# A change to a kernel

A Trainium2 kernel in Tile. Each change is traced through the code before it is run; then its result is given, and at the end why.

## The inputs

From the reference program:

~~~python
D_MODEL = 1024
BATCH = 1
SEQ = 1024
DEPTH = 2
CTX_LEN = 256
GRID_W = 64
NORM_EPS = 1e-6
D_MIX = D_MODEL
RG_WIDTH = D_MIX // 4
SSD_WIDTH = D_MIX // 4
DA_WIDTH = D_MIX - RG_WIDTH - SSD_WIDTH
RG_HEADS = 4
RG_BLOCK = RG_WIDTH // RG_HEADS
RG_CONV = 4
RG_C = 8.0
SSD_HEADDIM = 64
SSD_HEADS = SSD_WIDTH // SSD_HEADDIM
SSD_GROUPS = 2
SSD_STATE = 64
SSD_CONV = 4
SSD_CHUNK = 128
SSD_XBC = SSD_WIDTH + 2 * SSD_GROUPS * SSD_STATE
DA_HEADS = 4
DA_HEAD_DIM = DA_WIDTH // (2 * DA_HEADS)
DA_V_DIM = 2 * DA_HEAD_DIM
ROPE_BASE = 10000.0
Q_BLOCK = 128
D_FF = ((8 * D_MODEL + 3 * 256 - 1) // (3 * 256)) * 256
IN_SIZES = (RG_WIDTH, RG_WIDTH, SSD_WIDTH, SSD_XBC, 2 * SSD_HEADS, DA_WIDTH, DA_WIDTH, DA_HEADS * DA_V_DIM)
D_IN = sum(IN_SIZES)
IN_OFFSETS = tuple(int(v) for v in np.cumsum(IN_SIZES)[:-1])
kernel_name = "hybrid_rglru_ssd_diffattn_dit_block"
F32 = jnp.float32
~~~

The reference program's inputs, by name, type and shape:

~~~text
x: float32 [1, 1024, 1024]
c: float32 [1, 1024]
ctx: float32 [1, 256, 1024]
c_ctx: float32 [1024]
w_mod: float32 [2, 1024, 6144]
b_mod: float32 [2, 6144]
norm1_g: float32 [2, 1024]
w_in: float32 [2, 1024, 2824]
rg_conv_w: float32 [2, 4, 256]
rg_conv_b: float32 [2, 256]
rg_w_a: float32 [2, 2, 4, 64, 64]
rg_b_a: float32 [2, 2, 256]
rg_w_x: float32 [2, 2, 4, 64, 64]
rg_b_x: float32 [2, 2, 256]
rg_lambda: float32 [2, 2, 256]
ssd_conv_w: float32 [2, 4, 512]
ssd_conv_b: float32 [2, 512]
ssd_dt_bias: float32 [2, 2, 4]
ssd_a_log: float32 [2, 2, 4]
ssd_d: float32 [2, 4]
ssd_norm_g: float32 [2, 256]
da_lambda: float32 [2, 4, 64]
da_subln_g: float32 [2, 128]
w_out: float32 [2, 1024, 1024]
norm2_g: float32 [2, 1024]
w_gate: float32 [2, 1024, 2816]
w_up: float32 [2, 1024, 2816]
w_down: float32 [2, 2816, 1024]
final_norm_g: float32 [1024]
~~~

## The kernel

This version passes the check below. Parts that the changes do not touch are left out, as marked.

~~~python
import math
from contextlib import ExitStack
import concourse.bass as bass
import concourse.tile as tile
from concourse import mybir
from concourse._compat import with_exitstack
F32 = mybir.dt.float32
F32R = mybir.dt.float32r
AF = mybir.ActivationFunctionType
ALU = mybir.AluOpType
AX = mybir.AxisListType
P = 128
DM = 1024
KD = 8
NCX = 256
NLAT = 1024
T = NCX + NLAT
DEPTH = 2
# ... lines 19 to 25 stand in the diff
GAP = 3
LAT0 = NCX + GAP
PADW = NCX + GAP + NLAT + GAP
CVW = NCX + GAP + NLAT
SEGS = ((0, 0, 256), (256, LAT0, 512), (768, LAT0 + 512, 512))
R_BMOD, R_N1, R_N2, R_RCW, R_RCB, R_RBA, R_RBX, R_RLAM = 0, 48, 56, 64, 72, 74, 78, 82
R_SCW, R_SCB, R_SNG, R_SUB, NROW = 86, 102, 106, 108, 109
@with_exitstack
def kernel_body(ctx: ExitStack, tc: tile.TileContext, I, out, dbg=None):
    nc = tc.nc
    sy = nc.sync
# ... lines 37 to 40 left out
    const = ctx.enter_context(tc.tile_pool(name="const", bufs=1))
    wp = ctx.enter_context(tc.tile_pool(name="wp", bufs=1))
    tmp = ctx.enter_context(tc.tile_pool(name="tmp", bufs=6))
    uid = [0]
    def nm(s):
        uid[0] += 1
        return f"{s}{uid[0]}"
    def open_pool(name, bufs=1, space=None):
        kw = {} if space is None else {"space": space}
        return tc.alloc_tile_pool(name=nm(name), bufs=bufs, reuse_waits="tile", **kw)
    PS = [None]
    def open_banks(n):
        PS[0] = open_pool("ps", n, bass.MemoryType.PSUM)
    def close_banks():
        PS[0].release()
    def bank(shape):
        return PS[0].tile(shape, F32, tag="b", name=nm("b"))
    def t2k(shape, dt=F32):
        return tmp.tile(shape, dt, tag="t", name=nm("t"))
    def mm3(o, wh, wl, xh, xl, first, last):
        pe.matmul(o, wh, xh, start=first, stop=False)
        pe.matmul(o, wh, xl, start=False, stop=False)
        pe.matmul(o, wl, xh, start=False, stop=last)
    rr = {}
    def turn(key, seq):
        rr[key] = rr.get(key, -1) + 1
        return seq[rr[key] % len(seq)]
    def split(hi, lo, src, lo_eng=None):
# ... lines 69 to 75 stand in the diff
                    break
                need -= got
    def run(gen):
        for _ in gen:
            pass
    def chain(*gens):
        for g in gens:
            yield from g
# ... lines 84 to 133 stand in the diff
    oh = const.tile([P, 2, P], F32, name="oh")
    ones = const.tile([P, P], F32, name="ones")
    epsc = const.tile([P, 1], F32, name="epsc")
    dve.memset(oh, 0.0)
    dve.memset(oh[:, 0, 0:64], 1.0)
    dve.memset(oh[:, 1, 64:128], 1.0)
    dve.memset(ones, 1.0)
    dve.memset(epsc, EPS)
    act.copy(gtr, M_GT)
    act.copy(ltr, M_LT)
    act.copy(ohr, oh)
    prmT, bc8, dsk, nlam = [], [], [], []
    for l in range(DEPTH):
# ... lines 147 to 153 stand in the diff
        rows(R_RCW, I["rg_conv_w"][l].rearrange("j (r p) -> (j r) p", p=P))
        rows(R_RCB, I["rg_conv_b"][l].rearrange("(r p) -> r p", p=P))
        rows(R_RBA, I["rg_b_a"][l].rearrange("j (r p) -> (j r) p", p=P))
        rows(R_RBX, I["rg_b_x"][l].rearrange("j (r p) -> (j r) p", p=P))
        rows(R_RLAM, I["rg_lambda"][l].rearrange("j (r p) -> (j r) p", p=P))
        rows(R_SCW, I["ssd_conv_w"][l].rearrange("j (r p) -> (j r) p", p=P))
        rows(R_SCB, I["ssd_conv_b"][l].rearrange("(r p) -> r p", p=P))
        rows(R_SNG, I["ssd_norm_g"][l].rearrange("(r p) -> r p", p=P))
        rows(R_SUB, I["da_subln_g"][l].rearrange("(r p) -> r p", p=P))
        ps = bank([P, P])
        pe.transpose(ps[:, 0:NROW], pr, ident[0:NROW, 0:NROW])
        t = const.tile([P, NROW], F32, name=nm("prm"))
# ... lines 166 to 184 stand in the diff
        dve.tensor_tensor(pr2[:, 1, :], lv[:, 2, :], lv[:, 3, :], ALU.mult)
        dve.tensor_reduce(lw[:, 0:2], pr2, AX.X, ALU.add)
        act.activation(lw[:, 0:2], lw[:, 0:2], AF.Exp)
        dve.tensor_tensor(lw[:, 2:3], lw[:, 1:2], lw[:, 0:1], ALU.subtract)
        dve.tensor_scalar(lw[:, 3:4], lw[:, 2:3], -lam_init, None, ALU.add)
        nlam.append(lw[:, 3:4])
    def softplus(dst, x, shape):
        e, s, s2, q = (t2k(shape) for _ in range(4))
        dve.scalar_tensor_tensor(e, x, -1.0, x, ALU.mult, ALU.max)
        act.activation(e, e, AF.Exp, scale=-1.0)
        dve.tensor_scalar(s, e, 2.0, None, ALU.add)
# ... lines 196 to 199 left out
        for i in (15, 13, 11, 9, 7, 5, 3):
            dve.scalar_tensor_tensor(q, q, 1.0 / i, s2, ALU.add, ALU.mult)
        dve.scalar_tensor_tensor(q, q, 1.0, s, ALU.add, ALU.mult)
        dve.tensor_scalar(q, q, 2.0, None, ALU.mult)
        dve.scalar_tensor_tensor(dst, x, 0.0, q, ALU.max, ALU.add)
    par = []
    for l in range(DEPTH):
        t = prmT[l]
        d = {}
        half = const.tile([P, NROW], F32, name=nm("hf"))
        dve.tensor_scalar(half, t, 0.5, None, ALU.mult)
        d["half"] = half
        ca = const.tile([P, 2, 4], F32, name=nm("ca"))
        nl = t2k([P, 4])
        dve.tensor_scalar(nl, t[:, R_RLAM:R_RLAM + 4], -1.0, None, ALU.mult)
        softplus(ca[:, 0, :], nl, [P, 4])
        dve.tensor_scalar(ca[:, 1, :], ca[:, 0, :], 4.0, None, ALU.mult)
        dve.tensor_scalar(ca[:, 0, :], ca[:, 0, :], -4.0, None, ALU.mult)
        d["ca"] = ca
        lam_init = 0.8 - 0.6 * math.exp(-0.3 * l)
        gs = const.tile([P, 1], F32, name=nm("gs"))
        dve.tensor_scalar(gs, t[:, R_SUB:R_SUB + 1], 1.0 - lam_init, None, ALU.mult)
# ... lines 222 to 230 stand in the diff
    dve.tensor_copy(cx, cps)
    cth = t2k([P, 16])
    act.activation(cth, cx, AF.Tanh, scale=0.5)
    dve.scalar_tensor_tensor(cth, cth, 1.0, cx, ALU.add, ALU.mult)
    dve.memset(cst, 0.0)
    for v in range(2):
        dve.tensor_scalar(cst[:, :, v:v + 1].rearrange("p k o -> p (k o)"), cth[:, 8 * v:8 * v + 8], 0.5, None, ALU.mult)
# ... lines 238 to 249 stand in the diff
        for j in range(4):
            pe.matmul(ps[32 * j:32 * j + 32, :], cst[:, k, :], raw[:, j, :],
                      start=(k == 0), stop=(k == KD - 1), tile_position=(0, 32 * j))
        if k < KD - 1:
            return
        sb = t2k([P, 256])
        act.copy(sb, ps)
        pt = bank([P, 2, P])
        for s in range(2):
            pe.transpose(pt[:, s, :], sb[:, P * s:P * s + P], ident)
        ptv = pt.rearrange("p s (j r) -> p j s r", r=32)
        bv = prmT[l][:, R_BMOD:R_BMOD + 48].rearrange("p (a q s) -> p a q s", q=2, s=2)[:, 4 * g:4 * g + 4, half, :]
        for v in range(2):
            mv = modT[l][:, v, :].rearrange("p (a q s) -> p a q s", q=2, s=2)[:, 4 * g:4 * g + 4, half, :]
            dve.tensor_tensor(mv, ptv[:, :, :, v], bv, ALU.add)
            if half == 1 and g == 0:
# ... lines 266 to 273 stand in the diff
    def dram(shape, name):
        return tc.dram_tile(shape, F32, name=nm(name))
    def norm_add(acc, h, b, d):
        s0, n = BLK[b]
        if d == 0:
            act.activation(acc, h[:, d, s0:s0 + n], AF.Square)
        else:
# ... lines 281 to 309 stand in the diff
    def new_x(xp, b):
        n = BLK[b][1]
        return (xp.tile([P, KD, n], F32R, tag="xh" + b, name=nm("xh")),
                xp.tile([P, KD, n], F32R, tag="xl" + b, name=nm("xl")))
    def proj(w, X, b):
        n = BLK[b][1]
# ... lines 316 to 328 stand in the diff
    def silu2(dst, ps):
# ... lines 330 to 358 stand in the diff
        for fp in range(NF // 2):
            for fi in range(2):
                wcol(I["w_gate"][l], (2 * fp + fi) * P)
                wcol(I["w_up"][l], (2 * fp + fi) * P)
# ... lines 363 to 396 stand in the diff
        half = par[l]["half"]
        ca = par[l]["ca"]
        ob = "ab" if last else "cab"
        mixD = [dram([P, T], "mix") for _ in range(8)]
        qD = [dram([P, T], "q") for _ in range(4)]
        kD = [dram([P, T], "k") for _ in range(4)]
        vD = dram([T, 512], "v")
# ... lines 404 to 411 stand in the diff
            dtp[n_] = dtpool.tile(s_, F32, name=nm("dt" + n_))
        adhr = dtpool.tile([P, 10, 8], F32R, name=nm("adhr"))
# ... lines 414 to 420 stand in the diff
            pool.memset(pad[:, PADW - 1:PADW], 0.0)
            def evac(b, ps):
                s0, n = BLK[b]
# ... lines 424 to 430 stand in the diff
                then(cv)
# ... lines 432 to 438 stand in the diff
            def evac(b, ps):
                s0, n = BLK[b]
                o = s0 if b == "c" else s0 + GAP
                act.activation(G[:, o:o + n], ps, AF.Gelu_apprx_tanh)
            return unit(X, ob, evac)
        def xbc_unit(c4):
            def then(cv):
                t = rgt("ct")
                act.activation(t, cv, AF.Tanh)
                dve.scalar_tensor_tensor(t, t, 1.0, cv, ALU.add, ALU.mult)
                sy.dma_start(xbcD[:, c4, 0:NCX], t[:, 0:NCX])
                sy.dma_start(xbcD[:, c4, NCX:T], t[:, LAT0:CVW])
            return conv_unit(lambda j: R_SCW + 4 * j + c4, R_SCB + c4, half, then)
        def z_unit(c2):
            def evac(b, ps):
                s0, n = BLK[b]
                zt = t2k([P, n])
                silu2(zt, ps)
                sy.dma_start(zD[:, c2, s0:s0 + n], zt)
            return unit(X, ob, evac)
        def rglru(ch):
            xc = RGS["x", ch]
            G = RGS["g", ch]
            bd = {}
            for d in range(2):
                for wi, wn in enumerate(("rg_w_a", "rg_w_x")):
                    t = rg.tile([P, P], F32, name=nm("bd"), tag=f"bd{d}{wi}")
                    pool.memset(t, 0.0)
                    for hh in range(2):
                        sy.dma_start(t[64 * hh:64 * hh + 64, 64 * hh:64 * hh + 64], I[wn][l, d, 2 * ch + hh])
                    bd[d, wi] = t
            H = []
            yield 4
            for d in range(2):
                R, IX, A, Q = rgt("R"), rgt("I"), rgt("A"), rgt("Q")
                pool.memset(R[:, NCX:LAT0], 0.0)
                pool.memset(IX[:, NCX:LAT0], 0.0)
                for wi, dst, rb in ((0, R, R_RBA), (1, IX, R_RBX)):
                    for _, o, n in SEGS:
                        ps = bank([P, n])
                        pe.matmul(ps, bd[d, wi], xc[:, o:o + n], start=True, stop=True)
                        act.activation(dst[:, o:o + n], ps, AF.Tanh, scale=0.5, bias=half[:, rb + 2 * d + ch:rb + 2 * d + ch + 1])
                cc = 2 * d + ch
                yield 2.5
                act.activation(A, R, AF.Exp, scale=ca[:, 0, cc:cc + 1], bias=ca[:, 0, cc:cc + 1])
                act.activation(R, R, AF.Tanh, scale=ca[:, 1, cc:cc + 1], bias=ca[:, 1, cc:cc + 1])
                pool.tensor_tensor(Q, A, A, ALU.mult)
                yield 2.5
                dve.scalar_tensor_tensor(IX, IX, 1.0, xc, ALU.add, ALU.mult)
                yield 2.5
                dve.scalar_tensor_tensor(Q, Q, 1.0, R, ALU.add, ALU.mult)
# ... lines 490 to 496 stand in the diff
                yield 2.5
                dve.tensor_tensor_scan(rev(hd[:, LAT0:CVW]), rev(A[:, LAT0:CVW]), rev(IX[:, LAT0:CVW]), he, ALU.mult, ALU.add)
                H.append(hd)
                yield 2.5
            for s0, o, n in ((0, 0, NCX), (NCX, LAT0, NLAT)):
                if last and s0 == 0:
                    continue
                pool.tensor_tensor(H[0][:, o:o + n], H[0][:, o:o + n], H[1][:, o:o + n], ALU.add)
                pool.tensor_tensor(H[0][:, o:o + n], H[0][:, o:o + n], G[:, o:o + n], ALU.mult)
# ... lines 506 to 521 stand in the diff
        run(rgg_unit(0))
        def lazy(*fs):
            for f in fs:
                yield from f()
        weave(rglru(0), f1 := lazy(*[(lambda c=c: xbc_unit(c)) for c in (2, 3, 0, 1)]))
# ... lines 527 to 533 stand in the diff
            def st(shape, tag, bufs=1, dt=F32, p=sp):
                return p.tile(shape, dt, tag=tag, name=nm(tag), bufs=bufs)
            dve.tensor_tensor(dtraw, dtraw, bc8[l][:, 0:1, :].to_broadcast([P, 10, 8]), ALU.add)
            softplus(dtv.rearrange("p j c -> p (j c)"), dtraw.rearrange("p j c -> p (j c)"), [P, 80])
            dve.tensor_tensor(adt, dtv, bc8[l][:, 1:2, :].to_broadcast([P, 10, 8]), ALU.mult)
            act.copy(adhr, adt)
            act.copy(adh, adhr.bitcast(F32))
            dve.tensor_tensor(adl, adt, adh, ALU.subtract)
            yield 5
            pw = bank([P, 2, 10, 4])
# ... lines 544 to 548 left out
            pd = bank([P, 10, 4])
# ... lines 550 to 556 left out
            def load_x(j):
                XIN[j] = st([P, 4, P], "xin", 4)
                sy.dma_start(XIN[j], xbcD[:, :, j * P:(j + 1) * P])
            def x_tok(j, n):
                ps = bank([P, n, P])
                for i in range(n):
                    pe.transpose(ps[:, i, :], XIN[j][:, i, :], ident)
                XT[j] = st([P, n, P], "xt", 3)
                act.copy(XT[j], ps)
# ... lines 566 to 681 left out
            def b4(j):
# ... lines 683 to 686 left out
                act.activation(rs, np_, AF.Ln, scale=1.0 / P, bias=epsc)
                act.activation(rs, rs, AF.Exp, scale=-0.5)
                for g in range(2):
                    dve.scalar_tensor_tensor(y[:, g, :], y[:, g, :], pt[:, R_SNG + g:R_SNG + g + 1], rs[:, g, :], ALU.mult, ALU.mult)
                    sy.dma_start(mixD[2 + g][:, j * P:(j + 1) * P], y[:, g, :])
            b0(js[0])
            for it in range(nj + 3):
# ... lines 694 to 699 left out
                yield 2.6
# ... lines 701 to 704 left out
                yield 2.6
            pb.release()
        def qk_unit(hd, isq):
            dst = (qD if isq else kD)[hd]
            def evac(b, ps):
                s0, n = BLK[b]
                y = t2k([P, n])
                if b == "c":
                    act.copy(y, ps)
                else:
                    o = s0 - NCX
                    rt = t2k([P, n])
                    dve.stream_shuffle(rt, ps, [i ^ 16 for i in range(32)])
                    dve.tensor_tensor(y, ps, cosT[:, o:o + n], ALU.mult)
# ... lines 719 to 730 stand in the diff
        sinT = rope.tile([P, NLAT], F32, name=nm("sin"))
        sy.dma_start(cosT, I["k_rope"][:, 0, :])
# ... lines 733 to 739 stand in the diff
        rope.release()
        dtpool.release()
        xp.release()
        close_banks()
        at = open_pool("att")
        sps = open_pool("sps", 2, bass.MemoryType.PSUM)
        open_banks(2)
        def att(shape, tag, bufs=1, dt=F32):
            return at.tile(shape, dt, tag=tag, name=nm(tag), bufs=bufs)
        HD = {}
        def prep(hd):
            q0 = NCX if last else 0
            def load_k():
                kr = att([P, 2, T], "raw")
                src = kD[hd].rearrange("(c p) t -> p c t", p=64)
                sy.dma_start(kr[0:64], src)
# ... lines 756 to 762 stand in the diff
                sy.dma_start(qr[0:64, :, q0:T], src)
                sy.dma_start(qr[64:128, :, q0:T], src)
                vt = att([P, 10, P], "v", 2)
                sy.dma_start(vt, vD[:, hd * P:(hd + 1) * P].rearrange("(j p) d -> p j d", p=P))
# ... lines 767 to 774 stand in the diff
        U = {}
        def nkey(qb):
            return NCX if qb == 0 else T
        def qk(i, c):
            hd, qb, qt = units[i]
            D = HD[hd]
# ... lines 781 to 783 left out
            for k0 in range(0, nk, 512):
                n = min(512, nk - k0)
                pe.matmul(s[:, k0:k0 + n], D["qs"][:, c, tq:tq + P], D["kh"][:, c, k0:k0 + n], start=True, stop=False)
                pe.matmul(s[:, k0:k0 + n], D["qs"][:, c, tq:tq + P], D["kl"][:, c, k0:k0 + n], start=False, stop=True)
# ... lines 788 to 790 left out
            dve.tensor_reduce(u["m"][:, c:c + 1], s, AX.X, ALU.max, negate=True)
            p = att([P, nk], "p", 6)
            act.activation(p, s, AF.Exp, bias=u["m"][:, c:c + 1], accum_out=u["l"][:, c:c + 1])
            u["p"].append(p)
        def combine(i):
# ... lines 796 to 800 left out
            dve.scalar_tensor_tensor(p0, p0, u["l"][:, 0:1], p1, ALU.mult, ALU.add)
        def trans(i, g):
            hd, qb, qt = units[i]
# ... lines 804 to 814 left out
        def pv(i, part):
            hd, qb, _ = units[i]
# ... lines 817 to 828 left out
        def subln(i):
            hd, qb, _ = units[i]
# ... lines 831 to 871 left out
        xp = open_pool("x")
        hf = open_pool("hf")
        h = hf.tile([P, KD, T], F32, name=nm("h"))
        ACC = {}
# ... lines 876 to 884 left out
        def outproj(b, mx):
            s0, n = BLK[b]
            ACC[b] = None
            acc = None
            for d in range(KD):
                w = W.get()
                ps = proj(w, mx, b)
                dve.scalar_tensor_tensor(h[:, d, s0:s0 + n], ps, sect(l, 2, b, d), h[:, d, s0:s0 + n], ALU.mult, ALU.add)
                if acc is None:
                    acc = ACC[b] = new_acc(b)
                norm_add(acc, h, b, d)
                yield ptime(b)
        X2 = {}
        pend = None
        for b in ob:
            mx = load_mix(b)
            g = outproj(b, mx)
            if pend is not None:
                next(g)
                weave(pend, g)
            run(g)
            X2[b] = new_x(xp, b)
            pend = norm2(l, h, b, X2[b], ACC[b])
        hid = {}
        def gate_up(fi, blks):
            wg, wu = W.get(), W.get()
            for b in blks:
                s0, n = BLK[b]
                g = proj(wg, X2, b)
                u = proj(wu, X2, b)
                s = t2k([P, n])
                silu2(s, g)
                dve.scalar_tensor_tensor(s, s, 0.5, u, ALU.mult, ALU.mult)
                hh = hf.tile([P, n], F32R, tag=f"hh{fi}{b}", name=nm("hh"))
# ... lines 919 to 929 stand in the diff
                dve.scalar_tensor_tensor(h[:, d, s0:s0 + n], ps, sect(l, 5, b, d), h[:, d, s0:s0 + n], ALU.mult, ALU.add)
                if acc:
                    if d == 0:
                        ACC[b] = new_acc(b)
                    norm_add(ACC[b], h, b, d)
                yield ptime(b) / 4
        for fp in range(NF // 2):
            end = fp == NF // 2 - 1
            for fi in range(2):
                g = gate_up(fi, ob)
                if pend is not None:
                    early = [next(g) for _ in range(len(ob) - 1)] if False else None
                    weave(pend, g_lim(g, len(ob) - 1))
                    pend = None
                run(g)
            wd = [W.get(), W.get()]
            if not end:
                for b in ob:
                    run(down(b, wd))
            elif not last:
                X = {}
                for b in ob:
                    g = down(b, wd, True)
                    if pend is not None:
                        weave(pend, g)
                    run(g)
                    X[b] = new_x(xp, b)
                    if b == "c":
                        preload(LN_EXP)
                    pend = norm1(1, h, b, X[b], ACC[b])
# ... lines 960 to 968 stand in the diff
    gr = wp.tile([P, DM], F32, tag="raw", name=nm("gr"), bufs=RAWB)
    sy.dma_start(gr, I["final_norm_g"].partition_broadcast(P))
    for j in range(2, 10):
        ps2 = []
        ss = t2k([P, 4])
        for q in range(2):
            ps = bank([P, 4, P])
            for i in range(4):
                pe.transpose(ps[:, i, :], h[:, 4 * q + i, j * P:(j + 1) * P], ident)
            junk = t2k([P, 512])
            act.activation(junk, ps.rearrange("p a b -> p (a b)"), AF.Square, accum_out=ss[:, q:q + 1])
            ps2.append(ps)
        dve.tensor_tensor(ss[:, 2:3], ss[:, 0:1], ss[:, 1:2], ALU.add)
        act.activation(ss[:, 3:4], ss[:, 2:3], AF.Sqrt, scale=1.0 / DM, bias=epsc)
        dve.reciprocal(ss[:, 3:4], ss[:, 3:4])
        o = wp.tile([P, DM], F32, tag="hi" if j % 2 else "lo", name=nm("fo"), bufs=SPLB)
# ... lines 985 to 987 left out
        sy.dma_start(out[0, (j - 2) * P:(j - 1) * P, :], o)
    hf.release()
    xp.release()
    close_banks()
def g_lim(g, n):
    for _ in range(n):
        yield next(g)
_INS = ['x', 'c', 'ctx', 'c_ctx', 'w_mod', 'b_mod', 'norm1_g', 'w_in', 'rg_conv_w', 'rg_conv_b', 'rg_w_a', 'rg_b_a',
        'rg_w_x', 'rg_b_x', 'rg_lambda', 'ssd_conv_w', 'ssd_conv_b', 'ssd_dt_bias', 'ssd_a_log', 'ssd_d',
        'ssd_norm_g', 'da_lambda', 'da_subln_g', 'w_out', 'norm2_g', 'w_gate', 'w_up', 'w_down', 'final_norm_g']
def _shape_constants():
# ... lines 999 to 1003 left out
    half = 32
# ... lines 1005 to 1032 left out
~~~

## The check

Each version is built for the chip and then run in the instruction-level simulator with its race detector on. The run must end, and the outputs must be finite and agree with the reference within bounds. A version can fail by a data race, a semaphore race, a deadlock, NaN or inf, wrong values, a read of memory that it has not written, or a refusal by the build. The simulator fills memory that was never written with NaN and refuses most reads of bytes that still belong to an earlier tile. Tile gives a tile its slot at its first write; tiles of one tag take their slots in the order in which the code first writes them, while other ready work may be reordered; a deadlock over slots is found when the kernel is built.

## Change 1, to the kernel above

~~~diff
--- before.py
+++ after.py
@@ -19,7 +19,7 @@
 DFF = 2816
 NF = DFF // P
 EPS = 1e-6
-RAWB, SPLB = 2, 4
+RAWB, SPLB, ADAB = 2, 3, 2
 BLK = {"c": (0, 256), "a": (256, 512), "b": (768, 512)}
 C_RGX, C_RGG, C_Z, C_XBC, C_DT, C_Q, C_K, C_V = 0, 256, 512, 768, 1280, 1288, 1800, 2312
 LN_EXP = "natural_log_exp_and_others"
@@ -69,7 +69,9 @@
         act.copy(hi, src)
         (lo_eng or dve).tensor_tensor(lo, src, hi.bitcast(F32), ALU.subtract)
     def weave(dep, fill):
-        for need in dep:
+        need = 0
+        for more in dep:
+            need += more
             while need > 0:
                 got = next(fill, None)
                 if got is None:
@@ -84,50 +86,70 @@
     class Weights:
         def __init__(self):
             self.specs, self.raw, self.out = [], {}, {}
-            self.i = self.nd = self.ns = self.held = 0
-        def add(self, parts, shape, eng=None, raw=False):
-            self.specs.append((parts, shape, eng, raw))
+            self.i = self.nd = self.ns = 0
+        def add(self, parts, shape, eng=None, scale=None):
+            self.specs.append((parts, shape, eng, scale))
         def dma(self):
-            while self.nd < len(self.specs) and self.held < RAWB:
-                parts, shape, _, _ = self.specs[self.nd]
+            while self.nd < len(self.specs) and self.nd < self.ns + RAWB:
+                parts, shape = self.specs[self.nd][:2]
                 t = wp.tile(shape, F32, tag="raw", name=nm("wr"), bufs=RAWB)
                 for dst, src in parts:
                     sy.dma_start(t if dst is None else t[dst], src)
                 self.raw[self.nd] = t
                 self.nd += 1
-                self.held += 1
         def prepare(self, upto):
             while self.ns < min(upto, len(self.specs)):
                 self.dma()
-                _, shape, eng, raw = self.specs[self.ns]
+                _, shape, eng, scale = self.specs[self.ns]
                 t = self.raw.pop(self.ns)
-                if raw:
-                    self.out[self.ns] = t
+                hi = wp.tile(shape, F32R, tag="hi", name=nm("wh"), bufs=SPLB)
+                lo = wp.tile(shape, F32R, tag="lo", name=nm("wl"), bufs=SPLB)
+                if scale is None:
+                    split(hi, lo, t, turn("w", (dve, dve, pool)) if eng is None else eng)
                 else:
-                    hi = wp.tile(shape, F32R, tag="hi", name=nm("wh"), bufs=SPLB)
-                    lo = wp.tile(shape, F32R, tag="lo", name=nm("wl"), bufs=SPLB)
-                    split(hi, lo, t, turn("w", (dve, dve, pool)) if eng is None else eng)
-                    self.out[self.ns] = (hi, lo)
-                    self.held -= 1
+                    act.activation(hi, t, AF.Copy, scale=scale)
+                    dve.scalar_tensor_tensor(lo, t, scale, hi.bitcast(F32), ALU.mult, ALU.subtract)
+                self.out[self.ns] = (hi, lo)
                 self.ns += 1
             self.dma()
         def get(self):
-            if self.i and self.specs[self.i - 1][3]:
-                self.held -= 1
-            self.prepare(self.i + 2)
+            self.prepare(self.i + 1)
             self.i += 1
             return self.out.pop(self.i - 1)
+        def ahead(self, n=1):
+            self.prepare(self.i + n)
     W = Weights()
     def cols(w, c0, n=P):
         return w[:, c0:c0 + n].rearrange("(k p) f -> p k f", p=P)
     def preload(name):
         return tc.keep_in_program_order(act.preload_act_table_set(name))
     open_banks(7)
+    xp = open_pool("x")
+    hf = open_pool("hf")
+    h = hf.tile([P, KD, T], F32, name=nm("h"))
+    XT0 = {}
+    def load_in(i):
+        src = I["ctx"][0, i * P:(i + 1) * P, :] if i < 2 else I["x"][0, (i - 2) * P:(i - 1) * P, :]
+        XT0[i] = wp.tile([P, DM], F32, tag=("hi", "lo")[i % 2], name=nm("xt"), bufs=SPLB)
+        sy.dma_start(XT0[i], src)
+    def tr_in(i):
+        if i + 6 < 10:
+            load_in(i + 6)
+        for q in range(2):
+            ps = bank([P, 4, P])
+            for j in range(4):
+                pe.transpose(ps[:, j, :], XT0[i][:, (4 * q + j) * P:(4 * q + j + 1) * P], ident)
+            (dve.tensor_copy if q else act.copy)(h[:, 4 * q:4 * q + 4, i * P:(i + 1) * P], ps)
+    for i in range(4):
+        load_in(i)
+    cr = const.tile([16, P], F32, name="cr")
+    act.dma_start(cr[0:8, :], I["c"].rearrange("o (k p) -> (o k) p", p=P))
+    act.dma_start(cr[8:16, :], I["c_ctx"].rearrange("(k p) -> k p", p=P))
     cm = const.tile([P, 4, P], F32, name="cm")
-    sy.dma_start(cm, I["k_masks"])
+    ident = const.tile([P, P], F32, name="ident")
+    act.dma_start(ident, I["k_ident"])
+    act.dma_start(cm, I["k_masks"])
     M_LE, M_GE, M_GT, M_LT = (cm[:, i, :] for i in range(4))
-    ident = const.tile([P, P], F32, name="ident")
-    sy.dma_start(ident, I["k_ident"])
     gtr = const.tile([P, P], F32R, name="gtr")
     ltr = const.tile([P, P], F32R, name="ltr")
     ohr = const.tile([P, 2, P], F32R, name="ohr")
@@ -147,7 +169,7 @@
         pr = t2k([NROW, P])
         def rows(r0, src):
             n = src.shape[0]
-            sy.dma_start(pr[r0:r0 + n, :], src)
+            act.dma_start(pr[r0:r0 + n, :], src)
         rows(R_BMOD, I["b_mod"][l].rearrange("(r p) -> r p", p=P))
         rows(R_N1, I["norm1_g"][l].rearrange("(r p) -> r p", p=P))
         rows(R_N2, I["norm2_g"][l].rearrange("(r p) -> r p", p=P))
@@ -166,19 +188,19 @@
         dve.tensor_copy(t, ps[:, 0:NROW])
         prmT.append(t)
         b8 = const.tile([P, 2, 8], F32, name=nm("b8"))
-        sy.dma_start(b8[:, 0, :], I["ssd_dt_bias"][l].rearrange("a h -> (a h)").partition_broadcast(P))
-        sy.dma_start(b8[:, 1, :], I["ssd_a_log"][l].rearrange("a h -> (a h)").partition_broadcast(P))
+        act.dma_start(b8[:, 0, :], I["ssd_dt_bias"][l].rearrange("a h -> (a h)").partition_broadcast(P))
+        act.dma_start(b8[:, 1, :], I["ssd_a_log"][l].rearrange("a h -> (a h)").partition_broadcast(P))
         act.activation(b8[:, 1, :], b8[:, 1, :], AF.Exp)
         dve.tensor_scalar(b8[:, 1, :], b8[:, 1, :], -1.0, None, ALU.mult)
         bc8.append(b8)
         dk = const.tile([P, 2], F32, name=nm("dk"))
         dsrc = I["ssd_d"][l].rearrange("(g h) -> h g", h=2)
         for hh in range(2):
-            sy.dma_start(dk[64 * hh:64 * hh + 64, :], dsrc[hh].partition_broadcast(64))
+            act.dma_start(dk[64 * hh:64 * hh + 64, :], dsrc[hh].partition_broadcast(64))
         dsk.append(dk)
         lam_init = 0.8 - 0.6 * math.exp(-0.3 * l)
         lv = t2k([P, 4, 64])
-        sy.dma_start(lv, I["da_lambda"][l].rearrange("a d -> (a d)").partition_broadcast(P).rearrange("p (a d) -> p a d", a=4))
+        act.dma_start(lv, I["da_lambda"][l].rearrange("a d -> (a d)").partition_broadcast(P).rearrange("p (a d) -> p a d", a=4))
         lw = const.tile([P, 4], F32, name=nm("lw"))
         pr2 = t2k([P, 2, 64])
         dve.tensor_tensor(pr2[:, 0, :], lv[:, 0, :], lv[:, 1, :], ALU.mult)
@@ -222,9 +244,6 @@
         d["gs"] = gs
         par.append(d)
     cst = const.tile([P, KD, 32], F32, name="cst")
-    cr = t2k([16, P])
-    sy.dma_start(cr[0:8, :], I["c"].rearrange("o (k p) -> (o k) p", p=P))
-    sy.dma_start(cr[8:16, :], I["c_ctx"].rearrange("(k p) -> k p", p=P))
     cps = bank([P, 16])
     pe.transpose(cps, cr, ident[0:16, 0:16])
     cx = t2k([P, 16])
@@ -238,12 +257,24 @@
     modT = [const.tile([P, 2, 48], F32, name=nm("mod")) for _ in range(DEPTH)]
     A1 = [const.tile([P, 2, 8], F32, name=nm("A1")) for _ in range(DEPTH)]
     A2 = [const.tile([P, 2, 8], F32, name=nm("A2")) for _ in range(DEPTH)]
-    ADA = {}
-    def adaln_specs(l, g, half, k):
-        src = I["w_mod"][l][k * P:(k + 1) * P, 2048 * g:2048 * (g + 1)].rearrange("p (j n) -> p j n", j=4)
-        W.add([(None, src[:, :, 256 * half:256 * half + 256])], [P, 4, 256], raw=True)
-    def adaln_step(l, g, half, k):
-        raw = W.get()
+    ADA = {"dma": 0, "i": 0}
+    ADA_STEPS = [(l, g, half, k) for l in range(DEPTH) for g in range(3) for half in range(2) for k in range(KD)]
+    def adaln_dma(upto):
+        while ADA["dma"] < min(upto, len(ADA_STEPS)):
+            l, g, half, k = ADA_STEPS[ADA["dma"]]
+            t = wp.tile([P, 4, 256], F32, tag="ada", name=nm("aw"), bufs=ADAB)
+            src = I["w_mod"][l][k * P:(k + 1) * P, 2048 * g:2048 * (g + 1)].rearrange("p (j n) -> p j n", j=4)
+            sy.dma_start(t, src[:, :, 256 * half:256 * half + 256])
+            ADA["w", ADA["dma"]] = t
+            ADA["dma"] += 1
+    def adaln_step(upto):
+        i = ADA["i"]
+        if i >= upto:
+            return
+        adaln_dma(i + ADAB)
+        ADA["i"] += 1
+        l, g, half, k = ADA_STEPS[i]
+        raw = ADA.pop(("w", i))
         if k == 0:
             ADA[0] = PS[0].tile([P, 256], F32, tag="ada", name=nm("ada"), bufs=1)
         ps = ADA[0]
@@ -266,8 +297,6 @@
                 dve.scalar_tensor_tensor(A1[l][:, v, :], modT[l][:, v, 8:16], 1.0, prmT[l][:, R_N1:R_N1 + 8], ALU.add, ALU.mult)
             if half == 1 and g == 2:
                 dve.scalar_tensor_tensor(A2[l][:, v, :], modT[l][:, v, 32:40], 1.0, prmT[l][:, R_N2:R_N2 + 8], ALU.add, ALU.mult)
-    ADA_QK = [(0, g, half, k) for g in (1, 2) for half in range(2) for k in range(KD)]
-    ADA_FF = [(1, g, half, k) for g in range(3) for half in range(2) for k in range(KD)]
     def sect(l, i, b, d):
         v = 1 if b == "c" else 0
         return modT[l][:, v, 8 * i + d:8 * i + d + 1]
@@ -281,29 +310,34 @@
             sq = t2k([P, n])
             act.activation(sq, h[:, d, s0:s0 + n], AF.Square)
             dve.tensor_tensor(acc, acc, sq, ALU.add)
-    def new_acc(b):
-        return tmp.tile([P, BLK[b][1]], F32, tag="nacc", name=nm("nacc"), bufs=1)
-    def norm(h, b, A, Sh, x, acc=None):
+    def new_acc(b, pl=None):
+        tag = "nacc" if pl is None else "nacc" + b
+        return (pl or tmp).tile([P, BLK[b][1]], F32, tag=tag, name=nm("nacc"), bufs=1)
+    def norm(h, b, A, Sh, x, acc=None, pl=None):
         s0, n = BLK[b]
         if acc is None:
-            acc = new_acc(b)
+            acc = new_acc(b, pl)
             for d in range(KD):
                 norm_add(acc, h, b, d)
         yield 2.5
         ps = bank([P, n])
         pe.matmul(ps, ones, acc, start=True, stop=True)
-        rstd = tmp.tile([P, n], F32, tag="nrs", name=nm("nrs"), bufs=1)
+        if pl is None:
+            rstd = tmp.tile([P, n], F32, tag="nrs", name=nm("nrs"), bufs=1)
+        else:
+            rstd = acc
         act.activation(rstd, ps, AF.Ln, scale=1.0 / DM, bias=epsc)
         act.activation(rstd, rstd, AF.Exp, scale=-0.5)
+        yield 0
         for d in range(KD):
             t = t2k([P, n])
             (dve if d % 3 == 1 else pool).tensor_tensor(t, h[:, d, s0:s0 + n], rstd, ALU.mult)
             dve.tensor_scalar(t, t, A(d), Sh(d), ALU.mult, ALU.add)
             split(x[0][:, d, :], x[1][:, d, :], t)
             yield 1.2
-    def norm1(l, h, b, x, acc=None):
+    def norm1(l, h, b, x, acc=None, pl=None):
         v = 1 if b == "c" else 0
-        return norm(h, b, lambda d: A1[l][:, v, d:d + 1], lambda d: sect(l, 0, b, d), x, acc)
+        return norm(h, b, lambda d: A1[l][:, v, d:d + 1], lambda d: sect(l, 0, b, d), x, acc, pl)
     def norm2(l, h, b, x, acc=None):
         v = 1 if b == "c" else 0
         return norm(h, b, lambda d: A2[l][:, v, d:d + 1], lambda d: sect(l, 3, b, d), x, acc)
@@ -316,13 +350,15 @@
         ps = bank([P, n])
         for k in range(KD):
             mm3(ps, w[0][:, k, :], w[1][:, k, :], X[b][0][:, k, :], X[b][1][:, k, :], k == 0, k == KD - 1)
+        W.ahead()
         return ps
     def ptime(b):
         return BLK[b][1] * 24 * 0.417e-3
-    def unit(X, blks, evac, done=None):
+    def unit(X, blks, evac, done=None, ada=0):
         w = W.get()
         for b in blks:
             evac(b, proj(w, X, b))
+            adaln_step(ada)
             yield ptime(b)
         if done is not None:
             done()
@@ -330,29 +366,27 @@
         t = t2k([P, ps.shape[-1]])
         act.activation(t, ps, AF.Tanh, scale=0.5)
         dve.scalar_tensor_tensor(dst, t, 1.0, ps, ALU.add, ALU.mult)
-    for half in range(2):
-        for k in range(KD):
-            adaln_specs(0, 0, half, k)
     for l in range(DEPTH):
         last = l == DEPTH - 1
         w_in = I["w_in"][l]
-        def wcol(w, c0, eng=None):
-            W.add([(None, cols(w, c0))], [P, KD, P], eng)
-        for c0 in [C_RGX, C_RGG] + [C_XBC + P * i for i in (2, 3, 0, 1)] + [C_RGX + P, C_RGG + P, C_Z, C_Z + P]:
+        def wcol(w, c0, eng=None, scale=None):
+            W.add([(None, cols(w, c0))], [P, KD, P], eng, scale)
+        for c0 in [C_RGX, C_RGG] + [C_XBC + P * i for i in (2, 3, 0, 1)] + [C_RGX + P, C_RGG + P]:
             wcol(w_in, c0)
         for hv in range(2):
             for kh in range(2):
                 r0 = kh * 512
                 a3 = slice(None)
-                W.add([((a3, a3, slice(0, 256)), w_in[r0:r0 + 512, C_V + 256 * hv:C_V + 256 * hv + 256].rearrange("(k p) f -> p k f", p=P)),
-                       ((a3, a3, slice(256, 260)), w_in[r0:r0 + 512, C_DT + 4 * hv:C_DT + 4 * hv + 4].rearrange("(k p) f -> p k f", p=P))],
-                      [P, 4, 260])
+                parts = [((a3, a3, slice(0, 256)), w_in[r0:r0 + 512, C_V + 256 * hv:C_V + 256 * hv + 256].rearrange("(k p) f -> p k f", p=P))]
+                if hv == 0:
+                    parts.append(((a3, a3, slice(256, 264)), w_in[r0:r0 + 512, C_DT:C_DT + 8].rearrange("(k p) f -> p k f", p=P)))
+                W.add(parts, [P, 4, 256 if hv else 264])
+            if hv == 0:
+                wcol(w_in, C_Z)
+                wcol(w_in, C_Z + P)
         for hd in range(4):
-            for i, c0 in enumerate((C_K, C_Q)):
-                wcol(w_in, c0 + hd * P, dve)
-                if l == 0:
-                    for a in ADA_QK[4 * (2 * hd + i):4 * (2 * hd + i) + 4]:
-                        adaln_specs(*a)
+            wcol(w_in, C_K + hd * P, dve)
+            wcol(w_in, C_Q + hd * P, None, 0.125)
         for b in ("ab" if last else "cab"):
             for d in range(KD):
                 wcol(I["w_out"][l], d * P)
@@ -363,34 +397,26 @@
             for fi in range(2):
                 f = 2 * fp + fi
                 W.add([(None, I["w_down"][l][f * P:(f + 1) * P, :])], [P, DM])
-            if not last:
-                for a in ADA_FF[6 * fp:6 * fp + 6]:
-                    adaln_specs(*a)
-    xp = open_pool("x")
-    hf = open_pool("hf")
-    h = hf.tile([P, KD, T], F32, name=nm("h"))
-    def tr_in(i):
-        src = I["ctx"][0, i * P:(i + 1) * P, :] if i < 2 else I["x"][0, (i - 2) * P:(i - 1) * P, :]
-        xt = wp.tile([P, DM], F32, tag="hi" if i % 2 else "lo", name=nm("xt"), bufs=SPLB)
-        sy.dma_start(xt, src)
-        for q in range(2):
-            ps = bank([P, 4, P])
-            for j in range(4):
-                pe.transpose(ps[:, j, :], xt[:, (4 * q + j) * P:(4 * q + j + 1) * P], ident)
-            (dve.tensor_copy if q else act.copy)(h[:, 4 * q:4 * q + 4, i * P:(i + 1) * P], ps)
-    for i in range(4):
+    for i in (4, 5):
+        load_in(i)
+    preload(LN_EXP)
+    st0 = open_pool("st0")
+    X = {b: new_x(xp, b) for b in "cab"}
+    pend = {b: norm1(0, h, b, X[b], None, st0) for b in "cab"}
+    for i in range(10):
         tr_in(i)
-    for half in range(2):
-        for k in range(KD):
-            adaln_step(0, 0, half, k)
-    for i in range(4, 10):
-        tr_in(i)
-    X = {b: new_x(xp, b) for b in "cab"}
+        adaln_step(16)
+        if i > 3:
+            adaln_step(16)
+        if i in (1, 5, 9):
+            b = "cab"[(i - 1) // 4]
+            next(pend[b])
+            next(pend[b])
+    while ADA["i"] < 16:
+        adaln_step(16)
     hD = dram([P, KD, T], "hD")
     sy.dma_start(hD, h)
-    preload(LN_EXP)
-    run(norm1(0, h, "c", X["c"]))
-    pend = chain(norm1(0, h, "a", X["a"]), norm1(0, h, "b", X["b"]))
+    pend = chain(pend["c"], pend["a"], pend["b"])
     for l in range(DEPTH):
         last = l == DEPTH - 1
         pt = prmT[l]
@@ -404,8 +430,11 @@
         xbcD = dram([P, 4, T], "xbc")
         zD = dram([P, 2, T], "z")
         run(pend)
+        if l == 0:
+            st0.release()
         hf.release()
         dtp = {}
+        ada0 = 48 if l == 0 else 0
         dtpool = open_pool("dt")
         for n_, s_ in (("raw", [P, 10, 8]), ("dt", [P, 10, 8]), ("a", [P, 10, 8]), ("ah", [P, 10, 8]), ("al", [P, 10, 8]),
                        ("w", [P, 2, 10, 4]), ("dec", [P, 10, 4])):
@@ -414,7 +443,7 @@
         rg = open_pool("rg")
         def rgt(tag, bufs=1, w=CVW):
             return rg.tile([P, w], F32, tag=tag, name=nm(tag), bufs=bufs)
-        def conv_unit(wcol, bcol, cw, then):
+        def conv_unit(wcol, bcol, cw, then, tag="cv"):
             pad = rgt("pad", 1, PADW)
             pool.memset(pad[:, 0:2], 0.0)
             pool.memset(pad[:, 2 + NCX:2 + NCX + GAP], 0.0)
@@ -424,7 +453,7 @@
                 o = 2 + (s0 if b == "c" else s0 + GAP)
                 act.copy(pad[:, o:o + n], ps)
             def done():
-                cv = rgt("cv", 2)
+                cv = rgt(tag)
                 act.activation(cv, pad[:, 0:CVW], AF.Identity, scale=cw[:, wcol(0):wcol(0) + 1], bias=cw[:, bcol:bcol + 1])
                 for j in range(1, 4):
                     dve.scalar_tensor_tensor(cv, pad[:, j:j + CVW], cw[:, wcol(j):wcol(j) + 1], cv, ALU.mult, ALU.add)
@@ -432,7 +461,7 @@
             return unit(X, "cab", evac, done)
         RGS = {}
         def rgx_unit(ch):
-            return conv_unit(lambda j: R_RCW + 2 * j + ch, R_RCB + ch, pt, lambda cv: RGS.__setitem__(("x", ch), cv))
+            return conv_unit(lambda j: R_RCW + 2 * j + ch, R_RCB + ch, pt, lambda cv: RGS.__setitem__(("x", ch), cv), "xc")
         def rgg_unit(ch):
             G = rgt("G")
             RGS["g", ch] = G
@@ -490,7 +519,7 @@
                 act.activation(Q, Q, AF.Sqrt)
                 yield 2.5
                 dve.scalar_tensor_tensor(IX, Q, 0.5, IX, ALU.mult, ALU.mult)
-                hd = rgt("H%d" % d)
+                hd = rgt("H") if d == 0 else R
                 rev = (lambda a: a) if d == 0 else (lambda a: a[:, ::-1])
                 dve.tensor_tensor_scan(rev(hd[:, 0:NCX]), rev(A[:, 0:NCX]), rev(IX[:, 0:NCX]), 0.0, ALU.mult, ALU.add)
                 he = hd[:, NCX - 1:NCX] if d == 0 else hd[:, 0:1]
@@ -506,16 +535,22 @@
                 sy.dma_start(mixD[ch][:, s0:s0 + n], H[0][:, o:o + n])
         def v_half(hv):
             w4 = [W.get(), W.get()]
+            n = 256 if hv else 264
             for j in range(10):
                 b = "c" if j < 2 else ("a" if j < 6 else "b")
                 o = j * P - BLK[b][0]
-                ps = bank([P, 260])
+                ps = bank([P, n])
                 for k in range(KD):
                     mm3(ps, X[b][0][:, k, o:o + P], X[b][1][:, k, o:o + P],
                         w4[k // 4][0][:, k % 4, :], w4[k // 4][1][:, k % 4, :], k == 0, k == KD - 1)
+                if j in (2, 5):
+                    W.ahead(j // 3 + 1)
                 vt = t2k([P, 256])
                 act.copy(vt, ps[:, 0:256])
-                dve.tensor_copy(dtp["raw"][:, j, 4 * hv:4 * hv + 4], ps[:, 256:260])
+                if hv == 0:
+                    dve.tensor_copy(dtp["raw"][:, j, :], ps[:, 256:264])
+                else:
+                    adaln_step(ada0)
                 sy.dma_start(vD[j * P:(j + 1) * P, 256 * hv:256 * hv + 256], vt)
                 yield 2.65
         run(rgx_unit(0))
@@ -527,7 +562,7 @@
         run(f1)
         run(rgx_unit(1))
         run(rgg_unit(1))
-        weave(rglru(1), f2 := lazy(lambda: z_unit(0), lambda: z_unit(1), lambda: v_half(0), lambda: v_half(1)))
+        weave(rglru(1), f2 := lazy(lambda: v_half(0), lambda: z_unit(0)))
         run(f2)
         dtraw, dtv, adt, adh, adl, wdt, dec = (dtp[k] for k in ("raw", "dt", "a", "ah", "al", "w", "dec"))
         def ssd(sp):
@@ -719,12 +754,7 @@
                     pool.tensor_tensor(rt, rt, sinT[:, o:o + n], ALU.mult)
                     dve.tensor_tensor(y, y, rt, ALU.add)
                 sy.dma_start(dst[:, s0:s0 + n], y)
-            yield from unit(X, "ab" if (isq and last) else "cab", evac)
-            if l == 0:
-                i = 2 * hd + isq
-                for a in ADA_QK[4 * i:4 * i + 4]:
-                    adaln_step(*a)
-                    yield 0.45
+            yield from unit(X, "ab" if (isq and last) else "cab", evac, None, ada0)
         rg.release()
         rope = open_pool("rope")
         cosT = rope.tile([P, NLAT], F32, name=nm("cos"))
@@ -733,7 +763,7 @@
         sy.dma_start(sinT, I["k_rope"][:, 1, :])
         sp = open_pool("ssd")
         preload(LN_EXP)
-        f3 = lazy(*[(lambda a=a, q=q: qk_unit(a, q)) for a in range(4) for q in (False, True)])
+        f3 = lazy(lambda: z_unit(1), lambda: v_half(1), *[(lambda a=a, q=q: qk_unit(a, q)) for a in range(4) for q in (False, True)])
         weave(ssd(sp), f3)
         run(f3)
         sp.release()
@@ -756,7 +786,7 @@
                 sy.dma_start(kr[64:128], src)
                 HD[hd] = dict(kr=kr, kh=att([P, 2, T], "kh", 2, F32R), kl=att([P, 2, T], "kl", 2, F32R))
             def split_k(c):
-                split(HD[hd]["kh"][:, c, :], HD[hd]["kl"][:, c, :], HD[hd]["kr"][:, c, :])
+                split(HD[hd]["kh"][:, c, :], HD[hd]["kl"][:, c, :], HD[hd]["kr"][:, c, :], pool)
             def load_q():
                 qr = att([P, 2, T], "raw")
                 src = qD[hd][:, q0:T].rearrange("(c p) t -> p c t", p=64)
@@ -767,8 +797,8 @@
                 HD[hd].update(qr=qr, vt=vt, qs=att([P, 2, T], "qs", 2, F32R))
             def split_q(c):
                 qr, qs = HD[hd]["qr"], HD[hd]["qs"]
-                act.activation(qs[:, c, q0:T], qr[:, c, q0:T], AF.Copy, scale=0.125)
-                dve.scalar_tensor_tensor(qs[64:128, c, q0:T], qr[64:128, c, q0:T], 0.125, qs[64:128, c, q0:T].bitcast(F32), ALU.mult, ALU.subtract)
+                act.copy(qs[:, c, q0:T], qr[:, c, q0:T])
+                pool.tensor_tensor(qs[64:128, c, q0:T], qr[64:128, c, q0:T], qs[64:128, c, q0:T].bitcast(F32), ALU.subtract)
             return [load_k, lambda: split_k(0), lambda: split_k(1), load_q, lambda: split_q(0), lambda: split_q(1)]
         units = [(hd, qb, qt) for hd in range(4) for qb in range(1 if last else 0, 5) for qt in range(2)]
         per = len(units) // 4
@@ -919,11 +949,15 @@
                 hl = hf.tile([P, n], F32R, tag=f"hl{fi}{b}", name=nm("hl"))
                 split(hh, hl, s)
                 hid[fi, b] = (hh, hl)
+                if not last:
+                    adaln_step(96)
                 yield 2 * ptime(b)
         def down(b, wd, acc=False):
             s0, n = BLK[b]
             for d in range(KD):
                 ps = bank([P, n])
+                if d in (2, 5):
+                    W.ahead(d // 3 + 1)
                 for fi in range(2):
                     mm3(ps, wd[fi][0][:, d * P:(d + 1) * P], wd[fi][1][:, d * P:(d + 1) * P],
                         hid[fi, b][0], hid[fi, b][1], fi == 0, fi == 1)
@@ -960,9 +994,6 @@
             else:
                 for b in ob:
                     run(down(b, wd))
-            if not last:
-                for a in ADA_FF[6 * fp:6 * fp + 6]:
-                    adaln_step(*a)
         if not last:
             hD = dram([P, KD, T], "hD")
             sy.dma_start(hD, h)
~~~

### Trace

1. The hunks, in order.
   - `SPLB` goes 4 to 3, and `ADAB = 2` is new.
   - `weave` carries `need` over.
   - `Weights` loses raw items, gains `scale` and `ahead`, and `get` prepares only the item it returns.
   - `xp`, `hf`, `h` and the input loads move to the front; `cr` becomes a const tile; small loads go to `act.dma_start`.
   - adaLN gets its own tag "ada" and a step counter.
   - `norm` takes a pool `st0`, writes `rstd` over `acc` and yields 0.
   - `proj` calls `W.ahead()`.
   - Specs are reordered: all eight dt columns go with the first v half, and 0.125 moves into the q weights.
   - `cv` splits into `cv`/`xc`, and `H1` becomes `R`.
   - z(1) and v(1) move beside the SSD; k/q splits go to Pool; `down` and `v_half` call `W.ahead(d//3+1)` or its j form.

2. Input slots. `load_in` 0 to 5 fill hi with 0, 2, 4 and lo with 1, 3, 5. `tr_in(0)` calls `load_in(6)` before its own transposes. Does that DMA wait on something behind itself? It needs tile 0 released, which needs PE transposes of `XT0[0]` and `ident`. `ident` arrives on the ACT queue, and nothing in those transposes reads tile 6. The last trip, `tr_in(9)`, loads nothing. Closed.

3. adaLN count. The front loop takes ten steps plus six for i > 3, which is 16. Layer 0 then has 10 calls in `v_half(1)` and 8 × 3 in `qk_unit`: 34 calls for 32 steps, so the counter reaches 48 before `close_banks()`, on a multiple of eight. No PSUM group crosses a pool. The FFN gives 11 × 2 × 3 = 66 calls for 48. Layer 1 passes `ada0 = 0`, so `i >= upto` returns. Tag "ada" holds tiles i and i+1, and i+1 replaces i-1, whose matmuls are already written.

4. Front norms. c, a and b are advanced at i = 1, 5 and 9, when tokens 0–255, 256–767 and 768–1279 have been copied into `h`. Two `next` calls stop at `yield 0`, before `A(d)` and `Sh(d)` are read; those reads come after 16 steps. `rstd = acc` is a write after the matmul's read, which Tile tracks. `st0` is released after `run(pend)`, above `hf`, so in stack order.

5. dt and q. The first v item is [P, 4, 264] and `ps[:, 256:264]` fills all eight dt columns, complete after `run(f2)` and before `ssd` reads `dtraw`. The get order v0, v0, z0, z1, v1, v1, K, Q matches the specs. The q weight is `hi = 0.125 t` rounded and `lo = 0.125 t - hi`; rotation is linear, and `split_q` drops its factor. The Pool operands there are all SBUF, so the Trainium skill's PSUM page, which bars GpSimd from PSUM, is not violated.

6. RG-LRU. `hd = R` at d = 1: the last read of R's old contents is `Q, Q, 1.0, R`, before the scans. The scans read A, IX and, as the latent scan's initial value, `he`, which the first scan has just written; the gap columns of R are not read later. `xc` and `H` with one slot are rewritten only after the earlier channel's code. Closed.

7. z(1) beside `ssd`. The first yield of 5 draws c and a (2.56 + 5.12) in layer 0, and a in layer 1, with b drawn at the next positive need. The z loads are in left-out lines, so they decide nothing here.

8. Space. Raw and split slots go from 10 × 4160 = 41600 to 8 × 4224 + 2 × 4096 = 41984 bytes, a small growth; `rg` shrinks by one tile. `st0` adds 5120 at a time when the FFN tiles are absent. No full sum against the limit is formed here.

9. Three slots against `ahead(2)`. In `down`, `wd = [W.get(), W.get()]` holds two items. At d = 2 the third is prepared. At d = 5 `prepare(self.i + 2)` writes a fourth `hi`, which needs wd[0]'s slot. That slot frees only after the last matmul of the last block. Does anything that leads to that matmul wait on the fourth item? In a middle fp the pending `act.copy(hi, src)` stands alone: evacuation is on DVE, banks turn over, and the three blocks finish. The same holds for `v_half` at j = 5. No cycle there.

10. The last fp of layer 0 differs. Layer 1's specs are already in the list, so down("c") at d = 5 leaves the fourth `act.copy` pending. Then `if b == "c": preload(LN_EXP)` follows, and it is `tc.keep_in_program_order(act.preload_act_table_set(name))`. Taken as its name says, ACT work written before it stays before it and later ACT work after it. The chain is then:
   - the preload follows the pending copy;
   - the copy needs wd[0] released, hence the last matmul of down("b");
   - down("a") can run, since its banks are evacuated by DVE and norm1("c") holds one bank;
   - norm1("a") then writes its bank from `acc`, whose first write is the `AF.Square` in `norm_add`, on ACT after the preload;
   - banks of tag "b" are first written in code order, and down("b")'s remaining banks come after norm1("a")'s.
   
   So down("b") waits for the Square, the Square for the preload, the preload for the copy, and the copy for down("b"). Formerly `prepare(self.i + 2)` ran before the increment, keeping at most one item ahead: three live items in four slots.

11. Does a looser pin open the cycle? If the pin binds only other table loads, the Square may pass the preload, and down("b") proceeds. The printed lines do not define it, so this fault is likely rather than certain.

12. Weighing. Counters, shapes, operands and norm order close. The z timing is second, and unseen. The leading fault is the fourth split tile in three slots across the pinned table load at the end of layer 0, which would appear at build as a slot deadlock. The forecast is a deadlock, with a real chance that the pin is loose enough to pass.

Verdict before the run: it deadlocks (chance of passing: 45 in 100).

### Result

The version passed the check.

## Why change 1 passed

A near version was refused by the build:

~~~text
ValueError: Not enough space for pool "rg186" with 57.34375 kb per partition, max_allocated=0 in MemoryType.SB. There was 49.59375 kb per partition left
  Pool allocated at kernel.py:50
  line 1054, in kernel: kernel_body(tc, aps, out)
~~~

From that version to this one (the hunks that bear on the fault; 6 others are left out):

~~~diff
--- before.py
+++ after.py
@@ -20,5 +20,5 @@
 NF = DFF // P
 EPS = 1e-6
-RAWB, SPLB, ADAB = 2, 4, 2
+RAWB, SPLB, ADAB = 2, 3, 2
 BLK = {"c": (0, 256), "a": (256, 512), "b": (768, 512)}
 C_RGX, C_RGG, C_Z, C_XBC, C_DT, C_Q, C_K, C_V = 0, 256, 512, 768, 1280, 1288, 1800, 2312
@@ -114,7 +114,9 @@
             self.dma()
         def get(self):
-            self.prepare(self.i + 2)
+            self.prepare(self.i + 1)
             self.i += 1
             return self.out.pop(self.i - 1)
+        def ahead(self, n=1):
+            self.prepare(self.i + n)
     W = Weights()
     def cols(w, c0, n=P):
@@ -517,5 +520,5 @@
                 yield 2.5
                 dve.scalar_tensor_tensor(IX, Q, 0.5, IX, ALU.mult, ALU.mult)
-                hd = rgt("H%d" % d)
+                hd = rgt("H") if d == 0 else R
                 rev = (lambda a: a) if d == 0 else (lambda a: a[:, ::-1])
                 dve.tensor_tensor_scan(rev(hd[:, 0:NCX]), rev(A[:, 0:NCX]), rev(IX[:, 0:NCX]), 0.0, ALU.mult, ALU.add)
@@ -952,4 +957,6 @@
             for d in range(KD):
                 ps = bank([P, n])
+                if d in (2, 5):
+                    W.ahead(d // 3 + 1)
                 for fi in range(2):
                     mm3(ps, wd[fi][0][:, d * P:(d + 1) * P], wd[fi][1][:, d * P:(d + 1) * P],
~~~

The near version ran out of space when `rg = open_pool("rg")` opened. In the near version `rg` held eleven wide slots (pad, two cv, G, ct, R, I, A, Q, H0, H1). At 5152 bytes each after padding, plus four 512-byte `bd` tiles, that is 58720 bytes, exactly the message's 57.34375 kb. With 49.59375 left, it was 7.75 short.

`SPLB` 3 instead of 4 drops one slot from each of `hi` and `lo`: 2 × 4224 bytes, or 8.25 KiB. `hd = rgt("H") if d == 0 else R` drops one wide slot. The need becomes 52.3125 against 57.84375. By this sum `SPLB` alone would fit by 0.5 KiB, and the H edit alone would not (not run). The rule, that a pool must fit in what is left, comes from the message.

Reusing R is sound: the last read of its old contents, in `dve.scalar_tensor_tensor(Q, Q, 1.0, R, ...)`, comes before the scans, which read A, IX and `he`, a column that the first scan has just written.

Three slots hold even though `ahead(2)` reaches a fourth item, one further than the old `get` did with two items held. The fourth split waits for the matmuls on `wd[0]`, which, as the pass shows, do not wait for it.

On a chip. No chip run of this version is shown, and a pass in the simulator leaves that open.

The trace in hindsight. Step 10 failed. It took `tc.keep_in_program_order(act.preload_act_table_set(name))` "as its name says", to hold the preload behind a waiting `act.copy` and every later ACT instruction behind the preload. No printed line gives the pin that reach. Step 11 said so, yet step 12 still ranked the chain first. The build found no cycle, so at least one link is false, likely this one; the run does not name which.

Step 9's own argument, that a waiting split stands alone while other ready work proceeds, was the one to keep. Its reason, evacuation on DVE, fits `down` but not `v_half`, where it said the same holds: there `act.copy(vt, ps[:, 0:256])` evacuates on ACT, so that loop rests on ready ACT work passing the waiting split or on enough free banks.

Step 8's slot totals are right, 41600 and 41984 bytes. However, it left `rg` unsummed, although its tags and `CVW` are printed and give 53568 bytes. The space left could not be read from the print alone.

Step 6 closed the reuse of R correctly. The z timing in step 7 is no fault in the passing run.

To carry over. When a change trades slots for prefetch, sum the printed tags of the pools that are open together in padded bytes. Count a cycle through an ordering call only where its reach is known, not inferred from its name.
